# A change to a kernel

A Trainium2 kernel in raw Bass. Each change is traced through the code before it is run; then its result is given, and at the end why.

## The inputs

From the reference program:

~~~python
D_MODEL = 1024
BATCH = 1
SEQ = 256
DEPTH = 2
N_META = 16
N_HEADS = 16
N_KV_HEADS = 4
HEAD_DIM = 64
GQA_GROUP = N_HEADS // N_KV_HEADS
WINDOW = 128
BLOCK = 128
FRONT_PAD = (-N_META) % BLOCK
POOL_WINDOWS = (2, 4, 8, 16)
N_POOL_GROUPS = len(POOL_WINDOWS)
POOL_GROUP_DIM = D_MODEL // 8
POOL_DIM = N_POOL_GROUPS * POOL_GROUP_DIM
Q_DIM = N_HEADS * HEAD_DIM
KV_DIM = N_KV_HEADS * HEAD_DIM
IN_COLS = POOL_DIM + Q_DIM + 2 * KV_DIM + 2 * D_MODEL
SPLITS = [POOL_DIM, POOL_DIM + Q_DIM, POOL_DIM + Q_DIM + KV_DIM,
          POOL_DIM + Q_DIM + 2 * KV_DIM, POOL_DIM + Q_DIM + 2 * KV_DIM + D_MODEL]
D_FF = ((8 * D_MODEL // 3 + 127) // 128) * 128
RMS_EPS = 1e-6
NEG_INF = -1e30
FFN1_PRE, FFN1_POST, MIX_PRE, MIX_POST, FFN2_PRE, FFN2_POST = range(6)
kernel_name = "hybrid_pool_swa_gated_macaron"
_drawn_inputs = setup_inputs
def setup_inputs(seed: int = 0) -> dict:
    key = jax.random.key(seed)
    ks = jax.random.split(key, 13)
    nrm = lambda k, shape, fan_in: jax.random.normal(k, shape, jnp.float32) * (fan_in ** -0.5)
    x = jax.random.normal(ks[0], (BATCH, SEQ, D_MODEL), jnp.float32)
    meta_tokens = jax.random.normal(ks[1], (N_META, D_MODEL), jnp.float32)
    norm_g = 1.0 + 0.05 * jax.random.normal(ks[2], (DEPTH, 6, D_MODEL), jnp.float32)
    ffn_w_in = nrm(ks[3], (DEPTH, 2, D_MODEL, 2 * D_FF), D_MODEL)
    ffn_w_out = nrm(ks[4], (DEPTH, 2, D_FF, D_MODEL), D_FF)
    w_in = nrm(ks[5], (DEPTH, D_MODEL, IN_COLS), D_MODEL)
    pool_w_grp = nrm(ks[6], (DEPTH, N_POOL_GROUPS, POOL_GROUP_DIM, POOL_GROUP_DIM), POOL_GROUP_DIM)
    pool_scale = 1.0 + 0.05 * jax.random.normal(ks[7], (DEPTH, POOL_DIM), jnp.float32)
    w_pool_proj = nrm(ks[8], (DEPTH, POOL_DIM, D_MODEL), POOL_DIM)
    sinks = 0.5 * jax.random.normal(ks[9], (DEPTH, N_HEADS), jnp.float32)
    w_attn_proj = nrm(ks[10], (DEPTH, Q_DIM, D_MODEL), Q_DIM)
    w_o = nrm(ks[11], (DEPTH, D_MODEL, D_MODEL), D_MODEL)
    return {"x": x, "meta_tokens": meta_tokens, "norm_g": norm_g,
            "ffn_w_in": ffn_w_in, "ffn_w_out": ffn_w_out, "w_in": w_in,
            "pool_w_grp": pool_w_grp, "pool_scale": pool_scale,
            "w_pool_proj": w_pool_proj, "sinks": sinks,
            "w_attn_proj": w_attn_proj, "w_o": w_o}
def setup_inputs(seed=0):
    import zlib
    import numpy as np
    out = dict(_drawn_inputs(seed))
    spreads = {}
    factors = {'sinks': 5.523}
    for name, (base, spread) in spreads.items():
        noise = np.random.default_rng([zlib.crc32(name.encode()), seed]).standard_normal(out[name].shape)
        drawn = base * np.exp(spread * noise) if base else spread * noise
        out[name] = __import__('jax').numpy.asarray(drawn.astype(out[name].dtype))
    for name, factor in factors.items():
        out[name] = (out[name] * factor).astype(out[name].dtype)
    return out
~~~

## The kernel

This version passes the check below. Parts that the changes do not touch are left out, as marked.

~~~python
from contextlib import ExitStack
import numpy as np
import concourse.bass as bass
from concourse import mybir
F32 = mybir.dt.float32
F32R = mybir.dt.float32r
ALU = mybir.AluOpType
ACT = mybir.ActivationFunctionType
AX_X = mybir.AxisListType.X
ds = bass.ds
P = 128
D = 1024
SEQ = 256
META = 16
T = META + SEQ
DEPTH = 2
HEADS, KV_HEADS, DH = 16, 4, 64
WINDOW = 128
POOL_WINDOWS = (2, 4, 8, 16)
GROUPS = len(POOL_WINDOWS)
# ... lines 21 to 23 left out
FF = ((8 * D // 3 + 127) // 128) * 128
EPS = 1e-6
KD = D // P
KF = FF // P
UW = 2 * P
RING = 4
OUT_K = (6, 5, 6, 5)
OUT_K0 = (0, 6, 11, 17)
B1, B2 = slice(META, META + P), slice(META + P, T)
BAND = T + META + P
# ... lines 34 to 43 left out
PAD = POOL_WINDOWS[-1]
U_FFN_IN = (0, 66)
U_FFN_OUT = (22, 88)
U_K, U_V, U_Q, U_POOL, U_GATE, U_PP, U_AP, U_WO = 38, 39, 40, 44, 46, 54, 58, 62
UNITS = 104
N_IN, N_OUT = FF * 2 // UW, 16
assert N_IN == 22 and sum(OUT_K) == KF and UNITS % RING == 0
T_FFN_IN, T_FFN_OUT = (0, 108), (44, 152)
T_KV, T_Q, T_POOL, T_GATE, T_PP, T_AP, T_WO = 52, 56, 64, 68, 84, 92, 100
TILES = 160
F_FFN_IN, F_FFN_OUT = (0, 54), (22, 76)
F_KV, F_Q, F_POOL, F_GATE, F_PP, F_AP, F_WO = 26, 28, 32, 34, 42, 46, 50
FINISHERS = 80
# ... lines 57 to 63 stand in the diff
    return l < DEPTH - 1
def adds_to(n):
    return n // NORMS * sum(ADDS) + sum(ADDS[:n % NORMS])
# ... lines 67 to 80 left out
def token_major(l, f):
    return l == DEPTH - 1 and f == 1
def unit_dmas(u):
    return 2 if U_Q <= u < U_POOL else 4 if U_AP <= u < U_WO else 1
SLOT_DMAS = [sum(unit_dmas(u) for u in range(s, UNITS, RING)) for s in range(RING)]
# ... lines 86 to 92 stand in the diff
            return ctx.enter_context(nc.sbuf_tensor(name, shape, dt))
        def sem(name):
            return ctx.enter_context(nc.semaphore(name))
        raw = sb("raw", [P, RING, KD * UW])
        w_hi = sb("w_hi", [P, RING, KD * UW], F32R)
        w_lo = sb("w_lo", [P, RING, KD * UW], F32R)
        h = sb("h", [P, KD, T])
        x_hi = sb("x_hi", [P, KD, T], F32R)
        x_lo = sb("x_lo", [P, KD, T], F32R)
# ... lines 102 to 106 left out
        var = sb("var", [P, 4])
# ... lines 108 to 117 left out
        ident = sb("ident", [P, P])
        ones = sb("ones", [P, 1])
        g_all = sb("g_all", [P, DEPTH * NORMS * KD + DEPTH * GROUPS])
        g_cur = sb("g_cur", [P, NORMS * KD])
        half_g = sb("half_g", [P, KD])
        g_next = sb("g_next", [P, KD])
# ... lines 124 to 127 left out
        geo = sb("geo", [P, BAND + META + GROUPS * PAD + KD])
# ... lines 129 to 160 left out
        p0T = sq[0:32].rearrange("p a t -> p (a t)")[:, 0:HEADS * 32].rearrange("p (h k) -> p h k", h=HEADS)
        qT = y
        vT = gates[:, 2 * KD - 2:2 * KD, :]
# ... lines 164 to 170 stand in the diff
        bank = [ctx.enter_context(nc.psum_tensor(f"bank{b}", [P, 512], F32)) for b in range(8)]
        score_bank = (bank[2], bank[3])
# ... lines 173 to 181 stand in the diff
        out_stored = sem("out_stored")
        consts = sem("consts")
        hi_done = sem("hi_done")
        lo_done = sem("lo_done")
        unit_done = sem("unit_done")
# ... lines 187 to 199 stand in the diff
        xlo_ready = sem("xlo_ready")
        sq_done = sem("sq_done")
        sq_piece_done = sem("sq_piece_done")
# ... lines 203 to 252 left out
        def split_parts(u, pieces=1, l=0):
            s, n = u % RING, unit_k(u) * UW
            if token_major(l, 1) and u >= U_FFN_OUT[1]:
                n = END_K[(u - U_FFN_OUT[1]) % 6] * HALF_D
            if not U_Q <= u < U_POOL:
                cuts = [n // pieces * i for i in range(pieces + 1)]
                return [(raw[:, s, a:b], w_hi[:, s, a:b], w_lo[:, s, a:b]) for a, b in zip(cuts, cuts[1:])]
            from_raw = raw[:, s, :].rearrange("p (k s t c) -> p t k s c", s=2, t=2, c=DH)
            to_hi, to_lo = (w[:, s, :].rearrange("p (k t s c) -> p t k s c", s=2, t=2, c=DH) for w in (w_hi, w_lo))
            return [(from_raw[:, t], to_hi[:, t], to_lo[:, t]) for t in range(2)]
        block = ctx.enter_context(nc.Block())
# ... lines 264 to 278 stand in the diff
                s = u % RING
                to = raw[:, s, 0:unit_k(u) * UW].rearrange("p (k c) -> p k c", c=UW) if dst is None else dst
                sp.dma_start(to, src).then_inc(raw_landed[s], 16)
            def ffn_loads(l, f):
# ... lines 283 to 295 stand in the diff
                u0 = U_FFN_OUT[f]
                if token_major(l, f):
                    for n in range(2):
                        for g, (k, nk) in enumerate(zip(END_K0, END_K)):
                            u = u0 + 6 * n + g
                            slot_free(u, l)
# ... lines 302 to 310 left out
            for l in range(DEPTH):
# ... lines 312 to 315 left out
                for u in range(U_K, U_PP):
                    slot_free(u, l)
                    if u == U_POOL:
                        sp.wait_ge(unit_done, l * UNITS + U_K + RING)
                        sp.dma_start(w_grp[:, :, :], pool_w_grp[ds(l, 1)].rearrange("o g c d -> c (o g) d")
                                     ).then_inc(w_grp_in, 16)
                    if U_Q <= u < U_POOL:
                        c = q0 + (8 * ((u - U_Q) // 2) + 2 * ((u - U_Q) % 2)) * DH
                        to = raw[:, u % RING, :].rearrange("p (k s c) -> p k s c", s=2, c=P)
# ... lines 325 to 335 left out
                for m in range(4):
                    u = U_AP + m
                    slot_free(u, l)
                    to = raw[:, u % RING, :].rearrange("p (g t c) -> p g t c", g=2, t=4)
# ... lines 340 to 347 left out
            for b in range(2):
                for n in range(2):
                    c = slice(n * HALF_D, (n + 1) * HALF_D)
                    sp.wait_ge(out_ready, 2 * b + n + 1)
                    sp.dma_start(out[0, b * P:(b + 1) * P, c], out_sb[:, b, c]).then_inc(out_stored, 16)
            sp.wait_ge(out_stored, 16 * 4)
        @block.tensor
        def _(pe):
            pe.sem_inc(unit_done, RING)
            pe.sem_inc(ssq_done, 2)
            def weights(u, k, mt):
                s = u % RING
                return [w[:, s, k * UW + mt * P:k * UW + (mt + 1) * P] for w in (w_hi, w_lo)]
            def products(ps, w, a_hi, a_lo, start, stop, t0):
                pe.matmul(ps[:, t0:T], w[0], a_hi[:, t0:T], start=start, stop=False)
                pe.matmul(ps[:, t0:T], w[0], a_lo[:, t0:T], start=False, stop=False)
                return pe.matmul(ps[:, t0:T], w[1], a_hi[:, t0:T], start=False, stop=stop)
            def unit_split(u, l, more=0):
                pe.wait_ge(lo_done, l * UNITS + u + RING + 1 + more)
            def tile_free(t, l, lag, more=0):
                pe.wait_ge(tile_read, l * TILES + t - lag + 1 + TR0 + more)
            def deep_pair(u, l, a_hi, a_lo, operand_ready, t, t0=0):
                unit_split(u, l)
                unit_split(u + 1, l)
                for k in range(KD):
                    operand_ready(k)
                    for c in range(4):
# ... lines 375 to 378 left out
                        if k == KD - 1:
                            last.then_inc(first_done if c % 2 == 0 else unit_done, 1)
            def deep_three(u, l, q, x_at, starts, banks):
                for n in range(3):
                    unit_split(u + n, l)
                for k in range(KD):
# ... lines 385 to 392 left out
                    for c in range(6):
                        if (k, c) == SUM_AT:
                            sum_part(q, l, 0)
                        if (k, c) == SPREAD_AT:
                            spread_rms(q, l)
                        w = weights(u + c // 2, k, c % 2)
                        t0 = starts[c // 2]
                        if k < HIGH_FIRST:
                            pe.matmul(bank[banks[c]][:, t0:T], w[0], x_lo[:, k, t0:T], start=False, stop=False)
                            continue
# ... lines 403 to 427 stand in the diff
                last.then_inc(first_done if mt == 0 else unit_done, 1)
            def unit(u, l, t, banks, lag, nk, a_hi, a_lo, more=0, more_t=0, t0=0, between=None, fresh=False):
                unit_split(u, l, more)
                for mt in range(2):
                    if mt == 1 and between is not None:
                        between()
                    if mt == 1 or not fresh:
                        tile_free(t + mt, l, lag, more_t)
                    unit_tile(u, l, mt, banks[mt], nk, a_hi, a_lo, t0)
# ... lines 437 to 458 left out
            def spread_rms(q, l):
                pe.wait_ge(rt_ready, l * NORMS + q + 1)
                for b, (first, n) in enumerate(blocks(q, l)):
                    last = pe.transpose(small[:, S_BC + first:S_BC + first + n], rt[0:n, b:b + 1].to_broadcast([n, P]),
                                        ident[0:n, 0:n])
                last.then_inc(bcast_done, 1)
            def x_tile(n, l):
                pe.wait_ge(xlo_ready, l * 4 * KD + n + 1)
            def x_high_tile(n, l):
                pe.wait_ge(xhi_ready, l * 4 * KD + n + 1)
            def ffn(f, l, t0=0):
                u0, tile0 = U_FFN_IN[f], T_FFN_IN[f]
                in_turn = (((4, 5), FFN_LAG), ((2, 3), 4), ((0, 1), FFN_LAG), ((2, 3), 4))
                if l + f == 0:
                    first_pair()
# ... lines 474 to 483 stand in the diff
                if token_major(l, f):
                    return
                u0, tile0 = U_FFN_OUT[f], T_FFN_OUT[f]
                for u in range(N_OUT):
                    pair, j = u // 4 % 2, u % 4
                    unit_split(u0 + u, l)
                    pe.wait_ge(hid_ready, l * 2 * KF + f * KF + OUT_K0[j] + OUT_K[j])
                    for mt in range(2):
# ... lines 492 to 499 left out
                        if mt == 0 and j == 3:
                            last.then_inc(first_done, 1)
                    last.then_inc(unit_done, 1)
# ... lines 503 to 507 left out
            def turn_h(i):
                if i == 0:
                    pe.wait_ge(h_ready, DEPTH * 3 * KD)
# ... lines 511 to 516 left out
            def end_out(l):
                u0 = U_FFN_OUT[1]
                for n in range(2):
                    banks = END_BANKS[n]
                    for g, (k0, nk) in enumerate(zip(END_K0, END_K)):
# ... lines 522 to 536 left out
                        if last_unit:
                            for b in range(2):
                                for k in range(k0, k0 + nk):
                                    last = tile(k, b)
                                last.then_inc((y_tok_done, unit_done)[b], 1)
                        else:
# ... lines 543 to 545 left out
                            last.then_inc(unit_done, 1)
# ... lines 547 to 558 left out
            def rows(i):
# ... lines 560 to 620 left out
            def after_kv(l, t0):
# ... lines 622 to 648 left out
                def pool_unit(m):
                    unit(U_PP + m, l, T_PP + 2 * m, (2 * (m % 2), 2 * (m % 2) + 1), 2 if m == 0 else 4,
                         GROUPS, z_hi, z_lo, t0=t0)
# ... lines 652 to 677 left out
                spread_rms(3, l)
                keep_dense(WARM_X, o_hi)
                ffn(1, l, t0)
            pe.wait_ge(consts, 1)
            for _ in range(WARM_FIRST):
# ... lines 683 to 701 stand in the diff
                if l < DEPTH - 1:
                    after_kv(l, 0)
                else:
                    after_kv(l, META)
            end_out(DEPTH - 1)
        @block.scalar
        def _(act):
            act.sem_inc(silu_done, 2)
            act.sem_inc(sq_done, KD)
            def split_hi(u, l, more=0):
                act.wait_ge(raw_landed[u % RING], landed_at(u, l, more))
                act.wait_ge(unit_done, l * UNITS + u + 1 + (more * 4))
                for w, hi, _ in split_parts(u, l=l):
                    last = act.activation(hi, w, ACT.Copy)
                last.then_inc(hi_done, 1)
# ... lines 717 to 723 left out
            def last_square(n, last_bank, used):
                cut = blocks(n % NORMS, n // NORMS)[1][0]
                act.wait_ge(unit_done, used)
# ... lines 727 to 733 left out
            def x_high(columns, h_before, k):
                act.wait_ge(h_ready, h_before + k + 1)
                act.activation(x_hi[:, k, :], h[:, k, :], ACT.Copy, scale=columns[:, k:k + 1]).then_inc(xhi_ready, 1)
            def scale_h0(columns, by):
                act.activation(h0_scaled[:, :], h[:, 0, :], ACT.Copy, scale=columns[:, 0:1])
                act.activation(gain0[:, :], columns[:, 0:1], ACT.Copy, scale=by).then_inc(early_ready, 1)
# ... lines 740 to 798 left out
            def square_tok(n, b):
                if b == 0:
                    act.wait_ge(y_tok_done, n + 1)
                else:
                    act.wait_ge(unit_done, (DEPTH - 1) * UNITS + U_FFN_OUT[1] + 6 * (n + 1) + RING)
# ... lines 804 to 832 left out
            def take_pT(i, l):
# ... lines 834 to 837 left out
                if i % 2 == 1:
                    if i == 1:
                        act.wait_ge(consts, l + 2)
                    for b in range(2):
                        rows, cols = slice(2 * META * b, 2 * META * (b + 1)), slice(P * b, P * (b + 1))
                        last = act.activation(pT_meta[rows, i // 2 % 2, cols], pTm_bank[rows, 0:P], ACT.Copy)
                last.then_inc(pT_ready, 1)
            def tanh(m, l):
                act.wait_ge(tile_read, l * TILES + T_GATE + m + 1 + TR0)
                act.activation(gates[:, m, :], gates[:, m, :], ACT.Tanh, scale=0.5).then_inc(tanh_done, 1)
# ... lines 848 to 894 stand in the diff
                if b > 0:
                    act.wait_ge(first_sums_done, b)
                act.activation(scratch[0:n, 0:D], rows_of, ACT.Square, accum_out=first_sums[0:n, b:b + 1]
# ... lines 898 to 904 stand in the diff
                    split_hi(u, l)
                act.wait_ge(v_turned, l + 1)
                act.activation(v_tok[:, :, :], pT_bank[:, :].rearrange("p (b c) -> p b c", b=2), ACT.Copy
                               ).then_inc(v_ready, 1)
                act.activation(v_pair[:, :, :], pTm_bank[0:4 * META, KV_DIM:2 * KV_DIM].rearrange("p (j c) -> p j c", j=2),
                               ACT.Copy)
                act.activation(v_meta[:, :], pTm_bank[0:META, 0:KV_DIM], ACT.Copy).then_inc(v_ready, 1)
# ... lines 912 to 958 left out
                if l < DEPTH - 1:
                    pre_norm(l * NORMS + NORMS, g_next, l * 3 * KD + 3 * KD)
                    act.preload_act_table(ACT.Silu)
            end_out(DEPTH - 1)
        @block.vector
# ... lines 964 to 969 stand in the diff
                    last = dve.tensor_tensor(lo, w, hi.bitcast(F32), ALU.subtract)
                last.then_inc(lo_done, 1)
            def split_lo_between(u, l, between):
                dve.wait_ge(hi_done, l * UNITS + u + 1)
                (w, hi, lo), (w2, hi2, lo2) = split_parts(u, 2)
                dve.tensor_tensor(lo, w, hi.bitcast(F32), ALU.subtract)
                between()
                dve.tensor_tensor(lo2, w2, hi2.bitcast(F32), ALU.subtract).then_inc(lo_done, 1)
            def tile_done(u, fin, l, mt, more_u=0, more_f=0):
                if mt == 0:
                    dve.wait_ge(first_done, l * FINISHERS + fin + 1 + more_f)
                else:
# ... lines 982 to 988 stand in the diff
                dve.tensor_copy(g_cur[:, :], g_all[:, ds(l * (NORMS * KD), NORMS * KD)])
                dve.tensor_copy(scale_cur[:, :], g_all[:, ds(l * GROUPS + scales, GROUPS)])
                for g in range(2):
                    dve.tensor_copy(sink_cur[:, 8 * g:8 * g + 8].rearrange("p (t s) -> p s t", s=2),
                                           sink_all[:, ds(l * HEADS + 8 * g, 8)].rearrange("p (s t) -> p s t", s=2)
                                    ).then_inc(sinks_set, 1)
                dve.wait_ge(sinks_set, 2 * l + 2)
# ... lines 996 to 1002 stand in the diff
                    dve.tensor_scalar(var[:, 0:2], first_sums[:, 0:2], 1.0 / D, EPS, ALU.mult, ALU.add)
                    dve.tensor_scalar(var[0:META, 2:3], first_sums[0:META, 2:3], 1.0 / D, EPS, ALU.mult, ALU.add
                                      ).then_inc(var_ready, 1)
                    return
                dve.wait_ge(ssq_done, l * NORMS + q + 2)
                dve.tensor_scalar(var[:, 0:3], small[:, S_SUM:S_SUM + 3], 1.0 / D, EPS, ALU.mult, ALU.add
# ... lines 1009 to 1022 left out
            def take_rms(q, l):
                dve.wait_ge(bcast_done, l * NORMS + q + 1)
                dve.tensor_copy(r[:, :], small[:, S_BC:S_BC + T]).then_inc(r_ready, 1)
# ... lines 1026 to 1031 left out
            def x_low(at, columns, k):
                dve.wait_ge(xhi_ready, at + k + 1)
                dve.scalar_tensor_tensor(out=x_lo[:, k, :], in0=h[:, k, :], scalar=columns[:, k:k + 1],
                                         in1=x_hi[:, k, :].bitcast(F32), op0=ALU.mult, op1=ALU.subtract
                                         ).then_inc(xlo_ready, 1)
            def boundary(n, l, at, columns):
# ... lines 1038 to 1042 left out
                def update(k):
                    dve.wait_ge(t_ready, l * 3 * KD + n * KD + k + 1)
                    dve.scalar_tensor_tensor(out=h[:, k, :], in0=tmp[:, k % 2, 0:T], scalar=1.0 if n == 1 else 0.5,
                                             in1=h[:, k, :], op0=ALU.mult, op1=ALU.add).then_inc(h_ready, 1)
                dve.wait_ge(bcast_done, l * NORMS + 2 * n + 2)
# ... lines 1048 to 1050 left out
                dve.scalar_tensor_tensor(out=x_hi[:, 0, :], in0=tmp[:, 0, 0:T], scalar=gain0[:, 0:1], in1=h0_scaled[:, :],
                                         op0=ALU.mult, op1=ALU.add).then_inc(xhi_ready, 1)
                update(0)
                normed(1)
                dve.wait_ge(h_ready, l * 3 * KD + KD + n * KD + 1)
# ... lines 1056 to 1064 left out
            def take_gate(f, l, unit, mp=0):
                for j in range(2):
                    tile_done(U_FFN_IN[f] + unit, F_FFN_IN[f] + unit, l, j, mp * 2, mp * 2)
                    dve.wait_ge(silu_done, l * 2 * KF + f * KF + unit + j + 1 + mp * 2)
                    dve.tensor_tensor(gate_r[:, j, :], bank[4 * (unit // 2 % 2) + j][:, 0:T], r[:, :], ALU.mult).then_inc(tile_read, 1)
            def take_up(f, l, unit, mp=0, banks=(2, 3)):
                for j in range(2):
                    tile_done(U_FFN_IN[f] + unit, F_FFN_IN[f] + unit, l, j, mp * 2, mp * 2)
                    dve.wait_ge(hf_ready, l * 2 * KF + f * KF + unit - 1 + j + 1 + mp * 2)
                    dve.tensor_tensor(up_r[:, j, :], bank[banks[j]][:, 0:T], r[:, :], ALU.mult).then_inc(tile_read, 1)
            def ffn(f, l):
                u0 = U_FFN_IN[f]
                if l + f == 0:
                    mean_square(0, 0)
                    split_lo(u0 + 3, l)
                else:
                    mean_square(4 * f, l)
                    dve.wait_ge(rt_ready, l * NORMS + 4 * f + 1)
                    split_lo(u0 + 3, l)
# ... lines 1084 to 1089 stand in the diff
                        (take_gate if j % 2 == 0 else take_up)(f, l, 2 + j, i * 2)
                        split_lo(u0 + 5 + j, l, i * 4)
                for j in range(18, 22):
                    (take_up if j % 2 == 1 else take_gate)(f, l, j, 0)
                    split_lo(u0 + j + 3, l)
# ... lines 1095 to 1097 left out
                def take_out(i, between=None):
                    for j in range(2):
# ... lines 1100 to 1102 left out
                        if (i, j) == (3, 1):
                            dve.wait_ge(sq_done, (l * NORMS + 4 * f + 2) * KD)
                        dve.tensor_copy(y[:, 2 * i + j, :], bank[2 * (i % 2) + j][:, 0:T]).then_inc(tile_read, 1)
# ... lines 1106 to 1123 left out
            def take(u, fin, l, banks, how, last_square=None, between=None):
                for j in range(2):
# ... lines 1126 to 1130 left out
                    how(j, bank[banks[j]][:, 0:T]).then_inc(tile_read, 1)
            def spread_v(l):
                dve.wait_ge(tile_read, l * TILES + T_KV + 4 + TR0)
                dve.wait_ge(consts, l + 2)
                for side in range(2):
                    rows = slice(side * DH, (side + 1) * DH)
# ... lines 1137 to 1152 left out
            def take_gate_tile(m, l):
                tile_done(U_GATE + m // 2, F_GATE + m // 2, l, m % 2)
                dve.tensor_tensor(gates[:, m, :], bank[m % 2][:, 0:T], r[:, :], ALU.mult).then_inc(tile_read, 1)
# ... lines 1156 to 1159 left out
            def softmax0_shift(l):
                dve.wait_ge(s0_done, l + 1)
                dve.wait_ge(consts, l + 2)
# ... lines 1163 to 1182 left out
            def bias_and_max(i, l):
# ... lines 1184 to 1188 left out
                for b, keys in enumerate((slice(0, T), slice(T, BAND))):
                    last = dve.tensor_tensor_reduce(out=s[:, keys], in0=score_bank[i % 2][:, keys], in1=minus_distance[:, keys],
                                                    scale=-slopes()[head_at(i)], scalar=minus_sink[:, i:i + 1], op0=ALU.add,
# ... lines 1192 to 1213 left out
            def mix(g, l):
                dve.wait_ge(win_done, l * GROUPS + g + 1)
                dve.scalar_tensor_tensor(out=pool_u[:, g, PAD:], in0=win[:, g % 2, PAD:],
                                         scalar=1.0 / POOL_WINDOWS[g], in1=pool_u[:, g, PAD:],
                                         op0=ALU.mult, op1=ALU.subtract).then_inc(mixed_ready, 1)
# ... lines 1219 to 1226 left out
            def gated(first_gate, n, u, fin, l):
                b = 2 * (n % 2)
                dve.wait_ge(tanh_done, l * 2 * KD + first_gate + 2 * n + 2)
                def how(j, ps):
                    g = gates[:, first_gate + 2 * n + j, :]
                    return dve.scalar_tensor_tensor(out=g, in0=g, scalar=1.0, in1=ps, op0=ALU.add, op1=ALU.mult)
                take(u, fin, l, (b, b + 1), how)
            def merge_lo(m, l):
                dve.wait_ge(xhi_ready, l * 4 * KD + 2 * KD + m + 1)
# ... lines 1236 to 1276 stand in the diff
                split_lo(41, l)
                take_rms(2, l)
                take(U_K, F_KV, l, KVQ_BANKS[0:2], lambda j, ps: dve.tensor_tensor(kT[:, j, :], ps, r[:, :], ALU.mult))
# ... lines 1280 to 1374 left out
            def end_out(l):
# ... lines 1376 to 1379 left out
                dve.wait_ge(raw_landed[G_SLOT], landed_at(u0 + N_END, l))
# ... lines 1381 to 1398 left out
        def _(pool):
            pool.sem_inc(hf_ready, 2)
            pool.sem_inc(acc_done, ADDS[0])
            pool.memset(ident[:, :], 0.0).then_inc(win_step, 1)
# ... lines 1403 to 1407 left out
            pool.affine_select(out=ident[:, :], in_=ident[:, :], compare_op=ALU.not_equal, fill=1.0, base=0,
                               pattern=[[-1, P]], channel_multiplier=1).then_inc(consts, 1)
            def add_squares(q, l):
                for m in range(1, ADDS[q] + (0 if q == 3 else 1)):
                    pool.wait_ge(sq_done, (l * NORMS + q) * KD + m + 1)
                    if m == 1:
                        pool.wait_ge(ssq_done, l * NORMS + q + 1)
                        pool.tensor_tensor(acc[:, :], sq[:, 0, :], sq[:, 1, :], ALU.add).then_inc(acc_done, 1)
                    else:
                        pool.wait_ge(acc_done, adds_to(l * NORMS + q) + m - 1)
# ... lines 1418 to 1421 left out
            def ffn(f, l):
# ... lines 1423 to 1425 left out
                with pool.Fori(0, KF // 2) as i:
                    for j in range(2):
# ... lines 1428 to 1435 left out
                        pool.tensor_tensor(hid_lo[:, ds(i * 2 + j, 1), :].rearrange("p o t -> p (o t)"), hid_f[:, j, :],
                                           hid_hi[:, ds(i * 2 + j, 1), :].rearrange("p o t -> p (o t)").bitcast(F32),
                                           ALU.subtract).then_inc(hid_ready, 1)
                if not token_major(l, f):
                    add_squares(4 * f + 1, l)
            def window(g, l):
                done = sum(n + 2 for n in range(g))
                src, at = pool_u[:, g, :], 0
                for d in range(g + 1):
                    lag = 1 << d
# ... lines 1446 to 1454 left out
                pool.sem_inc(win_done, 1)
# ... lines 1456 to 1464 left out
            for l in range(DEPTH):
# ... lines 1466 to 1471 left out
                pool.memset(s0[:, :, :], 0.0).then_inc(consts, 1)
                pool.wait_ge(consts, l + 2)
# ... lines 1474 to 1481 left out
                for m in range(KD):
                    pool.wait_ge(tile_read, l * TILES + T_AP + m + 1 + TR0)
                    pool.tensor_tensor(gates[:, m, :], gates[:, m, :], gates[:, KD + m, :], ALU.add
                                       ).then_inc(merged, 1)
                add_squares(3, l)
                ffn(1, l)
# ... lines 1488 to 1494 stand in the diff
SUM_AT, SPREAD_AT = (6, 2), (7, 2)
FFN_BANKS, KVQ_BANKS = (0, 1, 6, 3, 4, 5), (6, 1, 2, 3, 4, 5)
S0_STEPS, S0_SHIFTED = 10, 5
def geometry_table():
    keys = np.arange(T)
    parts = []
    for first, n_keys in ((META + P, T), (META, META + P)):
        d = (first + np.arange(P))[:, None] - keys[None, :n_keys]
        parts.append(np.where(keys[None, :n_keys] < META, 0.0, np.where((d >= 0) & (d < WINDOW), -d, -FAR)))
    k = np.arange(META)
    mask = np.where(k[None, :] <= (np.arange(P)[:, None] % META), 0.0, -1e30)
    parts.append(mask)
    t = np.arange(PAD) + 1
# ... lines 1508 to 1522 stand in the diff
    trunk(nc, *args)
    result = run_bass_kernel_spmd(nc, [arrays], core_ids=[0])
    return result.results[0]["out_h"]
~~~

## The check

Each version is built for the chip and then run in the instruction-level simulator with its race detector on. The run must end, and the outputs must be finite and agree with the reference within bounds. A version can fail by a data race, a semaphore race, a deadlock, NaN or inf, wrong values, a read of memory that it has not written, or a refusal by the build. The simulator fills memory that was never written with NaN and refuses most reads of bytes that still belong to an earlier tile.

## Change 1, to the kernel above

~~~diff
--- before.py
+++ after.py
@@ -57,7 +57,7 @@
 FFN_LAG = 8
 TR0 = FFN_LAG - 4
 NORMS = 6
-FIRST_PIECES = (4, 2)
+PIECES, PK = KD // 2, 2
 def blocks(q, l):
     return FIRST_TOKENS if l + q == 0 else LAST_TOKENS if l == DEPTH - 1 and q >= 3 else TOKENS
 def meta_queries(l):
@@ -86,7 +86,7 @@
 def landed_at(u, layer, more=0):
     upto = sum(unit_dmas(v) for v in range(u % RING, u + 1, RING))
     return (layer * SLOT_DMAS[u % RING] + upto + more) * 16
-def trunk(nc, x, meta_tokens, norm_g, ffn_w_in, ffn_w_out, w_in, pool_w_grp, pool_scale, w_pool_proj,
+def trunk(nc, x, meta_tokens, x_columns, norm_columns, norm_g, ffn_w_in, ffn_w_out, w_in, pool_w_grp, w_pool_proj,
           sinks, w_attn_proj, w_o, geometry, out):
     with ExitStack() as ctx:
         def sb(name, shape, dt=F32):
@@ -164,7 +164,6 @@
         first_x = gates[:, 0:8, :].rearrange("p a t -> p (a t)")[:, 0:2 * D].rearrange("p (b d) -> p b d", b=2)
         first_meta = gates[0:META, 8:12, :].rearrange("p a t -> p (a t)")[:, 0:D]
         n_rows = DEPTH * NORMS * KD + DEPTH * GROUPS
-        first_rows = gates[0:n_rows, 12, 0:P]
         h_tok = y[:, :, :].rearrange("p k t -> p (k t)")[:, 0:2 * D].rearrange("p (b d) -> p b d", b=2)
         out_sb = h[:, :, :].rearrange("p k t -> p (k t)")[:, 0:2 * D].rearrange("p (b d) -> p b d", b=2)
         sq_tok = sq[:, :, :].rearrange("p a t -> p (a t)")[:, 0:HALF_D]
@@ -173,9 +172,10 @@
         pT_bank, pTm_bank, o_bank, small = bank[4], bank[5], bank[6], bank[7]
         warm = o_bank
         S_SUM, S_BC = 0, 128
-        inputs_in = sem("inputs_in")
-        rows_in = sem("rows_in")
-        second_half_in = sem("second_half_in")
+        columns_in = [sem(f"columns_in{p}") for p in range(PIECES)]
+        first_raw = [[sem(f"first_raw{u}_{p}") for p in range(PIECES - 1)] for u in range(2)]
+        norms_in = sem("norms_in")
+        tokens_in = sem("tokens_in")
         geo_in = sem("geo_in")
         raw_landed = [sem(f"raw_landed{s}") for s in range(RING)]
         w_grp_in = sem("w_grp_in")
@@ -187,13 +187,9 @@
         first_done = sem("first_done")
         tile_read = sem("tile_read")
         layer_consts = sem("layer_consts")
-        first_T = sem("first_T")
-        first_odd = sem("first_odd")
-        first_raw = sem("first_raw")
         first_sums_done = sem("first_sums_done")
         first_hi = sem("first_hi")
         first_lo = sem("first_lo")
-        rows_read = sem("rows_read")
         h_ready = sem("h_ready")
         t_ready = sem("t_ready")
         xhi_ready = sem("xhi_ready")
@@ -264,15 +260,15 @@
         WIN_STEPS = sum(g + 2 for g in range(GROUPS))
         @block.sync
         def _(sp):
-            sp.dma_start(first_rows[0:DEPTH * NORMS * KD, :], norm_g.rearrange("l n (k p) -> (l n k) p", p=P)
-                         ).then_inc(rows_in, 16)
-            sp.dma_start(first_x[:, :, 0:D // 2], x[0, :, 0:D // 2].rearrange("(b p) d -> p b d", b=2)
-                         ).then_inc(inputs_in, 16)
-            first_w = ffn_w_in[0:1, 0].rearrange("o (k p) n -> p (o k) n", p=P)[:, :, 0:UW]
-            first_to = raw[:, 0, :].rearrange("p (k c) -> p k c", c=UW)
-            sp.dma_start(first_to[:, 0:KD // 2, :], first_w[:, 0:KD // 2, :]).then_inc(first_raw, 16)
-            sp.dma_start(first_x[:, :, D // 2:D], x[0, :, D // 2:D].rearrange("(b p) d -> p b d", b=2)
-                         ).then_inc(second_half_in, 16)
+            sp.dma_start(g_all[:, :], norm_columns).then_inc(norms_in, 16)
+            first_w = ffn_w_in[0:1, 0].rearrange("o (k p) n -> p (o k) n", p=P)
+            for piece in range(PIECES):
+                k = slice(PK * piece, PK * (piece + 1))
+                sp.dma_start(h[:, k, :], x_columns[:, k, :]).then_inc(columns_in[piece], 16)
+                for u in range(2):
+                    to = raw[:, u, :].rearrange("p (k c) -> p k c", c=UW)
+                    sp.dma_start(to[:, k, :], first_w[:, k, u * FF:u * FF + UW]
+                                 ).then_inc(raw_landed[u] if piece == PIECES - 1 else first_raw[u][piece], 16)
             def slot_free(u, l, more=0):
                 sp.wait_ge(lo_done, l * UNITS + u + 1 + more)
             def load(u, src, dst=None):
@@ -283,13 +279,18 @@
                 w1 = ffn_w_in[ds(l, 1), f].rearrange("o (k p) n -> p (o k) n", p=P)
                 w2 = ffn_w_out[ds(l, 1), f].rearrange("o (k p) n -> p (o k) n", p=P)
                 u0 = U_FFN_IN[f]
-                for j in range(2):
-                    slot_free(u0 + j, l)
-                    if l == 0 and u0 + j == 0:
-                        load(0, first_w[:, KD // 2:KD, :], first_to[:, KD // 2:KD, :])
-                    else:
+                if l + f == 0:
+                    load(2, w1[:, :, UW:2 * UW])
+                    sp.dma_start(first_x, x[0].rearrange("(b p) d -> p b d", b=2)).then_inc(tokens_in, 16)
+                    load(3, w1[:, :, FF + UW:FF + 2 * UW])
+                    for j in range(2):
+                        slot_free(4 + j, 0)
+                        load(4 + j, w1[:, :, j * FF + 2 * UW:j * FF + 3 * UW])
+                else:
+                    for j in range(2):
+                        slot_free(u0 + j, l)
                         load(u0 + j, w1[:, :, j * FF:j * FF + UW])
-                with sp.Fori(0, N_IN - 5, 4) as i:
+                with sp.Fori(4 if l + f == 0 else 0, N_IN - 5, 4) as i:
                     for j in range(4):
                         slot_free(u0 + 2 + j, l, i)
                         load(u0 + 2 + j, w1[:, :, ds(i * (UW // 2) + (UW * (1 + j // 2) + j % 2 * FF), UW)])
@@ -403,25 +404,33 @@
                         last = products(bank[banks[c]], w, x_hi[:, k, :], x_lo[:, k, :], False, k == KD - 1, t0)
                         if k == KD - 1:
                             last.then_inc(first_done if c % 2 == 0 else unit_done, 1)
+            def first_piece(u, piece):
+                if piece == PIECES - 1:
+                    unit_split(u, 0)
+                else:
+                    pe.wait_ge(first_lo, 2 * piece + u + 1)
             def first_pair():
-                for c in range(2):
+                for k in range(KD):
+                    x_tile(k, 0)
+                    for c in range(4):
+                        if k % PK == 0 and c % 2 == 0:
+                            first_piece(c // 2, k // PK)
+                        last = products(bank[c], weights(c // 2, k, c % 2), x_hi[:, k, :], x_lo[:, k, :],
+                                        k == 0, k == KD - 1, 0)
+                        if k == KD - 1:
+                            last.then_inc(first_done if c % 2 == 0 else unit_done, 1)
+            def first_third(t, banks, lag):
+                pe.wait_ge(first_lo, 2 * PIECES - 1)
+                for mt in range(2):
+                    if mt == 1:
+                        spread_rms(0, 0)
+                    tile_free(t + mt, 0, lag)
                     for k in range(KD):
-                        if k % (KD // FIRST_PIECES[c]) == 0:
-                            piece = k * FIRST_PIECES[c] // KD
-                            if piece < FIRST_PIECES[c] - 1:
-                                pe.wait_ge(first_lo, c * (FIRST_PIECES[0] - 1) + piece + 1)
-                            else:
-                                unit_split(c, 0)
-                        if c == 0:
-                            x_tile(k, 0)
-                        if k == 0:
-                            pe.wait_ge(h_ready, 2 * c + 2)
-                            pe.wait_ge(first_odd, c + 1)
-                        for mt in range(2):
-                            last = products(bank[2 * c + mt], weights(c, k, mt), x_hi[:, k, :], x_lo[:, k, :],
-                                            k == 0, k == KD - 1, 0)
-                            if k == KD - 1:
-                                last.then_inc(first_done if mt == 0 else unit_done, 1)
+                        if mt == 0 and k == KD // 2:
+                            unit_split(2, 0)
+                        last = products(bank[banks[mt]], weights(2, k, mt), x_hi[:, k, :], x_lo[:, k, :],
+                                        k == 0, k == KD - 1, 0)
+                    last.then_inc(first_done if mt == 0 else unit_done, 1)
             def unit_tile(u, l, mt, b, nk, a_hi, a_lo, t0=0):
                 for k in range(nk):
                     last = products(bank[b], weights(u, k, mt), a_hi[:, k, :], a_lo[:, k, :], k == 0, k == nk - 1, t0)
@@ -474,10 +483,11 @@
                 else:
                     deep_three(u0, l, 4 * f, (0, 3 * KD)[f], (t0, t0, t0), FFN_BANKS)
                 for j, (banks, lag) in enumerate(in_turn):
-                    if j == 0 and l + f > 0:
+                    if j == 0:
+                        if l + f == 0:
+                            first_third(tile0 + 4, banks, lag)
                         continue
-                    unit(u0 + 2 + j, l, tile0 + 4 + 2 * j, banks, lag, KD, x_hi, x_lo, t0=t0,
-                         between=(lambda: spread_rms(4 * f, l)) if j == 0 else None, fresh=j == 1 and l + f > 0)
+                    unit(u0 + 2 + j, l, tile0 + 4 + 2 * j, banks, lag, KD, x_hi, x_lo, t0=t0, fresh=j == 1 and l + f > 0)
                 with pe.Fori(0, (N_IN - 6) // 4) as i:
                     for j, (banks, lag) in enumerate(in_turn):
                         unit(u0 + 6 + j, l, tile0 + 12 + 2 * j, banks, lag, KD, x_hi, x_lo, i * 4, i * 8, t0)
@@ -683,19 +693,6 @@
                 pe.matmul(warm[:, :], ident[:, :], ident[:, :].unsqueeze(1).to_broadcast([P, 4, P]), start=True, stop=True)
             for _ in range(WARM_SHORT):
                 pe.matmul(warm[:, 0:2 * P], ident[:, :], ident[:, :].unsqueeze(1).to_broadcast([P, 2, P]), start=True, stop=True)
-            pe.wait_ge(inputs_in, 16 * 2)
-            for k in range(KD):
-                if k == 2:
-                    pe.wait_ge(rows_in, 16 * 2)
-                    pe.transpose(small[:, 0:n_rows], first_rows, ident[0:n_rows, 0:n_rows]).then_inc(first_T, 1)
-                if k == KD // 2:
-                    pe.wait_ge(second_half_in, 16)
-                if k == KD - 1:
-                    pe.wait_ge(rows_read, 1)
-                b = bank[k]
-                pe.transpose(b[:, 0:META], first_meta[:, k * P:(k + 1) * P], ident[0:META, 0:META])
-                pe.transpose(b[:, B1], first_x[:, 0, k * P:(k + 1) * P], ident[:, :])
-                pe.transpose(b[:, B2], first_x[:, 1, k * P:(k + 1) * P], ident[:, :]).then_inc(first_T, 1)
             for l in range(DEPTH):
                 ffn(0, l)
                 deep_three(U_K, l, 2, KD, (0, 0, 0 if l < DEPTH - 1 else META), KVQ_BANKS)
@@ -848,47 +845,33 @@
             def merge_hi(m, l):
                 act.wait_ge(merged, l * KD + m + 1)
                 act.activation(x_hi[:, m, :], gates[:, m, :], ACT.Copy, scale=0.5).then_inc(xhi_ready, 1)
-            act.dma_start(first_meta, meta_tokens).then_inc(inputs_in, 16)
-            act.dma_start(first_rows[DEPTH * NORMS * KD:n_rows, :], pool_scale.rearrange("l (g p) -> (l g) p", p=P)
-                          ).then_inc(rows_in, 16)
             act.preload_act_table(ACT.Silu)
-            def first_h(k):
-                act.wait_ge(first_T, k + 1 if k < 2 else k + 2)
-                act.activation(h[:, k, :], bank[k][:, 0:T], ACT.Copy).then_inc(first_odd, 1)
             def first_operand(k):
-                if k % 2 == 0:
-                    act.wait_ge(h_ready, k + 2)
+                act.activation(x_hi[:, k, :], h[:, k, :], ACT.Copy, scale=g_all[:, k:k + 1]).then_inc(xhi_ready, 1)
+            def first_split(u, piece):
+                last = piece == PIECES - 1
+                if last:
+                    act.wait_ge(raw_landed[u], landed_at(u, 0))
                 else:
-                    act.wait_ge(first_odd, k // 2 + 1)
-                act.activation(x_hi[:, k, :], h[:, k, :], ACT.Copy, scale=g_next[:, k:k + 1]).then_inc(xhi_ready, 1)
-            def first_split(u, piece):
-                pieces = FIRST_PIECES[u]
-                if u == 0 and piece < pieces // 2:
-                    act.wait_ge(first_raw, 16)
-                else:
-                    act.wait_ge(raw_landed[u], landed_at(u, 0))
-                w, hi, _ = split_parts(u, pieces)[piece]
-                act.activation(hi, w, ACT.Copy).then_inc(hi_done if piece == pieces - 1 else first_hi, 1)
-            first_h(1)
-            act.wait_ge(layer_consts, 1)
-            for piece in range(4):
-                k = 2 * piece
-                first_operand(k)
-                if piece == 0:
-                    first_split(0, 0)
-                first_operand(k + 1)
-                if piece > 0:
-                    first_split(0, piece)
-                if piece < 3:
-                    first_h(k + 3)
+                    act.wait_ge(first_raw[u][piece], 16)
+                w, hi, _ = split_parts(u, PIECES)[piece]
+                act.activation(hi, w, ACT.Copy).then_inc(hi_done if last else first_hi, 1)
+            act.wait_ge(norms_in, 16)
+            for piece in range(PIECES):
+                act.wait_ge(columns_in[piece], 16)
+                first_operand(PK * piece)
+                first_operand(PK * piece + 1)
+                for u in range(2):
+                    first_split(u, piece)
+            act.wait_ge(raw_landed[2], landed_at(2, 0))
             for piece in range(2):
-                first_split(1, piece)
-            act.dma_start(geo[:, :], geometry).then_inc(geo_in, 16)
+                w, hi, _ = split_parts(2, 2)[piece]
+                act.activation(hi, w, ACT.Copy).then_inc((first_hi, hi_done)[piece], 1)
+            act.dma_start(first_meta, meta_tokens).then_inc(tokens_in, 16)
             act.dma_start(sink_all[:, :], sinks.rearrange("(o l) h -> o (l h)", o=1).to_broadcast([P, DEPTH * HEADS])
                           ).then_inc(geo_in, 16)
-            split_hi(2, 0)
-            act.wait_ge(inputs_in, 16 * 2)
-            act.wait_ge(second_half_in, 16)
+            act.dma_start(geo[:, :], geometry).then_inc(geo_in, 16)
+            act.wait_ge(tokens_in, 16 * 2)
             scratch = y[:, :, :].rearrange("p k t -> p (k t)")
             for b, rows_of in enumerate((first_x[:, 0, :], first_x[:, 1, :], first_meta)):
                 n = META if b == 2 else P
@@ -898,7 +881,7 @@
                                ).then_inc(first_sums_done, 1)
             for l in range(DEPTH):
                 ffn(0, l)
-                act.wait_ge(layer_consts, l + 2)
+                act.wait_ge(layer_consts, l + 1)
                 pre_norm(l * NORMS + 2, g_cur[:, 2 * KD:3 * KD], l * 3 * KD + KD)
                 act.preload_act_table(ACT.Exp)
                 for u in range(41, 46):
@@ -964,6 +947,7 @@
         def _(dve):
             dve.sem_inc(lo_done, RING)
             dve.sem_inc(tile_read, TR0)
+            dve.sem_inc(h_ready, KD)
             def split_lo(u, l, more=0):
                 dve.wait_ge(hi_done, l * UNITS + u + 1 + more)
                 for w, hi, lo in split_parts(u, l=l):
@@ -982,7 +966,6 @@
                     dve.wait_ge(unit_done, l * UNITS + u + RING + 1 + more_u)
             def layer_columns(l):
                 dve.wait_ge(geo_in, 32)
-                dve.wait_ge(rows_read, 1)
                 dve.wait_ge(xlo_ready, l * 4 * KD + KD)
                 dve.wait_ge(h_ready, l * 3 * KD + KD)
                 scales = DEPTH * NORMS * KD
@@ -996,7 +979,7 @@
                 dve.tensor_scalar(minus_sink[:, :], sink_cur[:, :], -1.0, None, ALU.mult)
                 dve.tensor_scalar(half_g[:, :], g_all[:, ds(l * (NORMS * KD) + (NORMS - 1) * KD, KD)], 0.5, None, ALU.mult)
                 dve.tensor_copy(g_next[:, :], g_all[:, ds(l * (NORMS * KD) + NORMS * KD, KD)]).then_inc(layer_consts, 1)
-                dve.wait_ge(layer_consts, l + 2)
+                dve.wait_ge(layer_consts, l + 1)
             def mean_square(q, l):
                 if l + q == 0:
                     dve.wait_ge(first_sums_done, 3)
@@ -1084,6 +1067,8 @@
                 take_rms(4 * f, l)
                 take_gate(f, l, 0)
                 take_up(f, l, 1, banks=FFN_BANKS[2:4] if l + f > 0 else (2, 3))
+                if l + f == 0:
+                    layer_columns(0)
                 split_lo(u0 + 4, l)
                 with dve.Fori(0, 4) as i:
                     for j in range(4):
@@ -1236,41 +1221,29 @@
                 dve.scalar_tensor_tensor(out=x_lo[:, m, :], in0=gates[:, m, :], scalar=0.5,
                                          in1=x_hi[:, m, :].bitcast(F32), op0=ALU.mult, op1=ALU.subtract
                                          ).then_inc(xlo_ready, 1)
-            def first_h(k):
-                dve.wait_ge(first_T, k + 1 if k < 2 else k + 2)
-                dve.tensor_copy(h[:, k, :], bank[k][:, 0:T]).then_inc(h_ready, 2)
             def first_split(u, piece):
-                pieces = FIRST_PIECES[u]
-                if piece == pieces - 1:
+                last = piece == PIECES - 1
+                if last:
                     dve.wait_ge(hi_done, u + 1)
                 else:
-                    dve.wait_ge(first_hi, u * (FIRST_PIECES[0] - 1) + piece + 1)
-                w, hi, lo = split_parts(u, pieces)[piece]
-                dve.tensor_tensor(lo, w, hi.bitcast(F32), ALU.subtract
-                                  ).then_inc(lo_done if piece == pieces - 1 else first_lo, 1)
-            first_h(0)
-            dve.wait_ge(first_T, 3)
-            dve.tensor_copy(g_next[:, :], small[:, 0:KD]).then_inc(layer_consts, 1)
-            first_h(2)
-            dve.tensor_copy(g_all[:, :], small[:, 0:n_rows]).then_inc(rows_read, 1)
-            dve.wait_ge(layer_consts, 1)
-            for piece in range(4):
-                k = 2 * piece
-                if piece == 0:
-                    x_low(0, g_next, k)
-                    first_split(0, 0)
-                    x_low(0, g_next, k + 1)
-                else:
-                    x_low(0, g_next, k)
-                    x_low(0, g_next, k + 1)
-                    first_split(0, piece)
-                if piece < 2:
-                    first_h(k + 4)
+                    dve.wait_ge(first_hi, 2 * piece + u + 1)
+                w, hi, lo = split_parts(u, PIECES)[piece]
+                dve.tensor_tensor(lo, w, hi.bitcast(F32), ALU.subtract).then_inc(lo_done if last else first_lo, 1)
+            dve.wait_ge(consts, 1)
+            dve.wait_ge(norms_in, 16)
+            for piece in range(PIECES):
+                dve.wait_ge(columns_in[piece], 16)
+                x_low(0, g_all, PK * piece)
+                x_low(0, g_all, PK * piece + 1)
+                for u in range(2):
+                    first_split(u, piece)
             for piece in range(2):
-                first_split(1, piece)
-            split_lo(2, 0)
+                dve.wait_ge(*((first_hi, 2 * PIECES - 1), (hi_done, 3))[piece])
+                w, hi, lo = split_parts(2, 2)[piece]
+                dve.tensor_tensor(lo, w, hi.bitcast(F32), ALU.subtract).then_inc((first_lo, lo_done)[piece], 1)
             for l in range(DEPTH):
-                layer_columns(l)
+                if l > 0:
+                    layer_columns(l)
                 ffn(0, l)
                 mean_square(2, l)
                 dve.wait_ge(rt_ready, l * NORMS + 3)
@@ -1488,7 +1461,7 @@
 END_BANKS = ((4, 5), (0, 1))
 G_SLOT = (U_FFN_OUT[1] + N_END) % RING
 Q_BANKS = ((4, 5), (0, 1), (2, 3), (0, 1))
-WARM_FIRST, WARM_SHORT = 2, 1
+WARM_FIRST, WARM_SHORT = 2, 3
 WARM_RMS, WARM_X = 10, 14
 META_STEP = 6
 HIGH_FIRST = 2
@@ -1508,15 +1481,25 @@
     parts.append(np.tile(np.concatenate([w / np.minimum(t, w) for w in POOL_WINDOWS])[None], (P, 1)))
     parts.append(np.array([[DH ** -0.5 / slopes()[head_at(2 * c + p // DH)] for c in range(KD)] for p in range(P)]))
     return np.concatenate(parts, axis=1).astype(np.float32)
-_INS = ["x", "meta_tokens", "norm_g", "ffn_w_in", "ffn_w_out", "w_in", "pool_w_grp", "pool_scale",
-        "w_pool_proj", "sinks", "w_attn_proj", "w_o"]
+_INS = ["x", "meta_tokens", "x_columns", "norm_columns", "norm_g", "ffn_w_in", "ffn_w_out", "w_in", "pool_w_grp",
+        "w_pool_proj", "sinks", "w_attn_proj", "w_o", "geometry"]
+def laid_out(inputs, name):
+    if name == "geometry":
+        return geometry_table()
+    if name == "x_columns":
+        tokens = np.concatenate([np.asarray(inputs["meta_tokens"]).reshape(META, D), np.asarray(inputs["x"])[0]])
+        return np.ascontiguousarray(tokens.T.reshape(KD, P, T).transpose(1, 0, 2))
+    if name == "norm_columns":
+        rows = [np.asarray(inputs[n]).reshape(-1, P) for n in ("norm_g", "pool_scale")]
+        return np.ascontiguousarray(np.concatenate(rows).T)
+    return np.ascontiguousarray(inputs[name])
 def kernel(**inputs):
     import concourse.bacc as bacc
     from concourse.bass_utils import run_bass_kernel_spmd
     nc = bacc.Bacc("TRN2", target_bir_lowering=False, num_devices=1)
     arrays, args = {}, []
-    for name in _INS + ["geometry"]:
-        a = geometry_table() if name == "geometry" else np.ascontiguousarray(inputs[name])
+    for name in _INS:
+        a = laid_out(inputs, name)
         arrays[f"in_{name}"] = a
         args.append(nc.dram_tensor(f"in_{name}", a.shape, F32, kind="ExternalInput").ap())
     args.append(nc.dram_tensor("out_h", (1, SEQ, D), F32, kind="ExternalOutput").ap())
~~~

### Trace

1. The hunks, in order.
   - `FIRST_PIECES` becomes `PIECES, PK = KD // 2, 2`, that is 4 pieces of 2 k-tiles.
   - `trunk` gains `x_columns` and `norm_columns` and loses `pool_scale`.
   - `first_rows` goes.
   - Seven semaphores go (`inputs_in`, `rows_in`, `second_half_in`, `first_T`, `first_odd`, `first_raw`, `rows_read`). `columns_in[4]`, `first_raw[2][3]`, `norms_in` and `tokens_in` arrive.
   - sync: `g_all`, `h`, and `raw` slots 0 and 1 are loaded directly; units 2 to 5 are unrolled.
   - tensor: `first_piece`, a k-outer `first_pair`, and `first_third` replace the transposes; more warm-up matmuls.
   - scalar: new prologue and unit 2 split; the `layer_consts` count drops by one.
   - vector: `h_ready` starts at KD, `layer_columns(0)` moves, new prologue.
   - host: `laid_out`.

2. Host layout against the reads. `norm_columns` is 2·6·8 = 96 rows from `norm_g` plus 8 from `pool_scale`, transposed to [128, 104]. `g_all` has 96 + 8 = 104 columns, and `scales = DEPTH * NORMS * KD` = 96 still finds the pool scales. `x_columns`: tokens [272, 1024], transposed, reshaped to (8, 128, 272), then [128, 8, 272], which is the shape of `h`. META rows come first, as in `B1 = slice(META, META + P)`. The order of `_INS` equals the parameters of `trunk`, with `out` appended. Values agree.

3. Weight loads. Does the unrolled start match the old `Fori` trip i = 0? Old j = 0..3 gave offsets UW, UW+FF, 2UW, 2UW+FF for units 2 to 5. The new loads give the same four. The loop then runs i = 4, 8, 12, 16, units 6 to 21. Units 2 and 3 skip `slot_free`, whose values 3 and 4 were already met by `sem_inc(lo_done, RING)`. Unit 4 waits for `lo_done` 5, unit 0's last split; unit 5 for 6. Slots are not overwritten early.

4. Landing counts. Pieces 0 to 2 use their own semaphores and the last piece uses `raw_landed[u]`, so each reaches 16 once; `landed_at(0, 0)` is 16. The Trainium skill says two in-flight DMAs sharing a semaphore make an intermediate count meaningless; here, in the prologue, only `tokens_in` and `geo_in` are shared, and both are awaited at their full total, 32. No partial-count wait exists.

5. Splits on scalar and vector. `split_parts(u, 4)` cuts 2048 at 512, which is 2·256, the DMA's `k` slice. Scalar's `first_hi` runs 1 (p0,u0), 2 (p0,u1), … 6 (p2,u1); piece 3 raises `hi_done` to 1 and 2. Unit 2's first half makes `first_hi` 7, its second `hi_done` 3. Vector waits `2 * piece + u + 1` = 1..6, then `hi_done` 1, 2, then 7 and 3. `first_lo` has the same numbering. A single engine makes each increment, in that order.

6. Operands. Scalar waits `norms_in` and `columns_in[piece]`, then writes `x_hi` for k = 2·piece and the next. Vector makes the same two waits itself, then `x_low(0, g_all, k)` waits `xhi_ready` k+1. Columns 0..7 of `g_all` are layer 0's first norm. The tensor engine waits `xlo_ready` k+1, which follows `x_hi` through vector's wait.

7. `first_pair`. At k = 0, 2, 4, 6 and c = 0, 2 it waits for the piece: `first_lo` 1, 2; 3, 4; 5, 6; then `lo_done` 5 and 6. Banks 0..3 hold four open groups, one per bank, so one group's start cannot clear another's bits. At k = 7 the increments are first, unit, first, unit, as `take_gate` and `take_up` expect. The removed `h_ready`/`first_odd` waits guarded banks read by `first_h`; both the transposes and those reads are gone, and the warm-up writes only bank 6.

8. `first_third`. It waits `first_lo` 7, then `unit_split(2, 0)`: `lo_done` 7 at k = 4. Banks 4, 5; `tile_free` needs 1 and 2 and the start value is `TR0` = 4. `spread_rms(0, 0)` sits before mt = 1. Could this cycle? It needs `rt_ready`, hence vector's `mean_square`, hence scalar's three squares, hence `tokens_in`. The token DMAs wait on no tensor result: sync issues `first_x` before its first `slot_free`, and scalar issues `first_meta` after unit 2's split. The chain ends.

9. `h_ready` at KD before `h` lands: who trusts the early count? `layer_columns` is on vector and reads only constants. Vector's `update` of `h` comes after vector's own `columns_in` waits, and scalar's reads of `h` follow its own waits too. The tensor engine reads `h` at the end, at `DEPTH * 3 * KD`. The old prologue added 4·2 = 8, so totals hold.

10. `layer_columns(0)` now sits after `take_up` in vector's `ffn(0, 0)`. Its wait for `geo_in` 32 needs scalar's two DMAs, issued before the squares that `take_gate` depends on, so nothing blocks. It increments `layer_consts` to 1; vector and scalar wait `l + 1`. Layer 1 makes 2. The `g_next` writer in the prologue is gone with its readers, so no stale count is met. `g_cur` and `half_g` are written before the later `boundary` on the same engine, with the printed wait in between. Scalar's hidden ffn body cannot be checked line by line; its printed constant users follow the wait.

11. Removed transitive waits. Vector and scalar used to learn of the pool's initial memsets through the transposes. Vector now has `dve.wait_ge(consts, 1)`. Scalar's prologue writes `x_hi`, `w_hi`, `y`, `first_sums` and reads `g_all`, `h`, `raw`, `gates`; later it takes vector's results. Which tiles the pool's hidden memsets fill is not printed. `y` and `gates` are reused only after vector has waited `first_sums_done` 3.

12. Remaining legality. Semaphores grow by 12 − 7 = 5 against the 256 on the core, of which some are reserved; the total cannot be formed from the print. No SBUF tile is added. The new DMAs are plain fp32 copies on sync and scalar, partitions in dim 0, with few descriptors. `norm_g` stays an input with no printed user; hidden lines may use it.

13. Weighing. Every new counter meets its waits on each printed trip, and the moved constants are ready before their printed readers. The riskiest access is `h` written by DMA while `h_ready` already stands at KD; the `columns_in[piece]` waits on both scalar and vector close it. What remains is a hidden pool memset or a hidden reader of a removed name. A pass is forecast.

Verdict before the run: it passes the check (chance of passing: 84 in 100).

### Result

The version passed the check. It also gave the right result on a Trainium2 chip.

## Why change 1 passed

A near version failed with a data race:

~~~text
RaceCondition: Single-core race (core 0)
WRITE(var) without proper synchronization with prior op WRITE(var) which is Pool instruction #7, but this WRITE is only synchronized with Pool instructions through #4.
Prior Instruction I-11621 :  PL Memset out=[dt.float32@var_set:[[4, 128], [1, 4]]] mode=Const constant=1065353216 
[cut]
~~~

From that version to this one:

~~~diff
--- before.py
+++ after.py
@@ -1230,4 +1230,5 @@
                 w, hi, lo = split_parts(u, PIECES)[piece]
                 dve.tensor_tensor(lo, w, hi.bitcast(F32), ALU.subtract).then_inc(lo_done if last else first_lo, 1)
+            dve.wait_ge(consts, 1)
             dve.wait_ge(norms_in, 16)
             for piece in range(PIECES):
~~~

The easiest break is the first write of `var`. The message names a Pool memset of `var` (constant 1065353216, the bits of 1.0f) as the prior write. The other write is likely vector's `dve.tensor_scalar(var[:, 0:2], ...)` in `mean_square(0, 0)`.

That write's own wait is `first_sums_done` 3, from scalar's squares, and vector's other prologue waits in the near version are on DMA arrivals and scalar's counts. Scalar's printed prologue waits on DMA arrivals and its own chain, never on Pool's setup. Before the change, vector's `first_h` waited `first_T`, raised by transposes that the tensor engine issues after `pe.wait_ge(consts, 1)`. Those transposes are gone.

In this version `dve.wait_ge(consts, 1)` at the head of vector's prologue orders Pool's setup before everything vector writes later. Pool's first printed `consts` increment sits on the final `affine_select` of `ident`. The memset of `var` is likely in the left-out Pool lines before it. The near version lacks only this wait, and its message says the write "is only synchronized with Pool instructions through #4" while the memset is #7.

The deciding rule, that two writes by different engines need a chain of waits, is in the message, and the Trainium skill's architecture page agrees. The near version on a chip: not run.

The trace in hindsight. The forecast was right. Step 11 decided it: it said that vector and scalar had learned of the pool's memsets through the transposes, and named `dve.wait_ge(consts, 1)` as vector's new wait. It did not reach `var`, and rested on left-out Pool memsets, saying "Which tiles the pool's hidden memsets fill is not printed". Step 13 then put the greatest risk on `h` and `columns_in[piece]`; those waits do hold, but the near run shows that the loss of the one `consts` line is enough to break the version. Step 10 also rested on scalar's hidden ffn body. The pass settles, for the simulator, the doubt about hidden memsets and hidden readers of removed names; the correct chip run shows only that this version gave the right result there.

To carry over. When a change removes the cross-engine steps that opened a kernel, check for each engine which waits still order its first write to each tile after another engine's initial memset of that tile.
